# A change to a kernel

A Trainium2 kernel in raw Bass. Each change is traced through the code before it is run; then its result is given, and at the end why.

## The inputs

From the reference program:

~~~python
D_MODEL = 1024
BATCH = 1
SEQ = 256
DEPTH = 2
HEAD_DIM = 128
MOBA_HEADS = 4
RET_HEADS = 4
MOBA_BLOCK = 256
MOBA_TOPK = 3
MOBA_QCHUNK = 32
RET_CHUNK = 128
CONV_WIDTH = 3
PEER_HEADS = 8
PEER_NKEYS = 128
PEER_NEXPERTS = PEER_NKEYS * PEER_NKEYS
PEER_TOPK = 16
PEER_DKEY = 256
PEER_TOKCHUNK = 128
ROPE_THETA = 10000.0
EPS = 1e-6
N_EVEN = (DEPTH + 1) // 2
N_ODD = DEPTH // 2
MOBA_W = MOBA_HEADS * HEAD_DIM
RET_W = RET_HEADS * HEAD_DIM
EVEN_SPLITS = (MOBA_W, MOBA_W, MOBA_W, RET_W, RET_W, RET_W, RET_W)
EVEN_IN = sum(EVEN_SPLITS)
EVEN_OUT_IN = MOBA_W + RET_W
DEPTH_2 = 1
N_META = 16
BLOCK = 128
PAD_FRONT = BLOCK - N_META
HEAD_DIM_2 = 64
FOX_HEADS = 8
SWA_Q_HEADS = 8
SWA_KV_HEADS = 2
WINDOW = 128
N_BUCKETS = 32
MAX_DISTANCE = 128
D_FF = 2816
NEG = -1e30
FORGET_BIAS_INIT = 2.0
FOX_W = FOX_HEADS * HEAD_DIM_2
SWA_QW = SWA_Q_HEADS * HEAD_DIM_2
SWA_KVW = SWA_KV_HEADS * HEAD_DIM_2
D_IN = 3 * FOX_W + FOX_HEADS + SWA_QW + 2 * SWA_KVW + 2 * D_MODEL
def setup_inputs(seed=0):
    out = dict(first_inputs(seed))
    for name, value in second_inputs(seed + 1).items():
        if name != "x":
            out[name + "_2"] = value
    return out
def setup_inputs(seed=0):
    import zlib
    import numpy as np
    out = dict(_drawn_inputs(seed))
    spreads = {}
    factors = {'norm_ffn': 4.555,
     'forget_bias_2': 38.912,
     'fox_q_norm_2': 3.734,
     'fox_k_norm_2': 4.102,
     'swa_q_norm_2': 5.887,
     'swa_k_norm_2': 5.759,
     'swa_sinks_2': 8.0}
    for name, (base, spread) in spreads.items():
        noise = np.random.default_rng([zlib.crc32(name.encode()), seed]).standard_normal(out[name].shape)
        drawn = base * np.exp(spread * noise) if base else spread * noise
        out[name] = __import__('jax').numpy.asarray(drawn.astype(out[name].dtype))
    for name, factor in factors.items():
        out[name] = (out[name] * factor).astype(out[name].dtype)
    return out
~~~

## The kernel

This version passes the check below. Parts that the changes do not touch are left out, as marked.

~~~python
from contextlib import ExitStack
import numpy as np
import concourse.bass as bass
from concourse import mybir
ALU = mybir.AluOpType
ACT = mybir.ActivationFunctionType
AX = mybir.AxisListType
F32 = mybir.dt.float32
F32R = mybir.dt.float32r
F16 = mybir.dt.float16
U32 = mybir.dt.uint32
P = 128
D = 1024
K = D // P
S = 256
META = 16
# ... lines 17 to 19 left out
NT = S // P
# ... lines 21 to 23 left out
RING = 4
AHEAD = 2
HELD = 40
HALF = 64
NKEYS = 128
PH = 8
TOPK = 16
GATE_SCALE = 2.0 ** 15
CANDS = 4 * TOPK + 4 * (TOPK - 4)
CHUNKS = NKEYS
# ... lines 34 to 42 left out
for _j in range(1, 16):
# ... lines 44 to 62 left out
for _j in range(2, QK2):
    MIX_ITEMS += [("proj", _j), ("mean", _j - 1)]
# ... lines 65 to 68 left out
SEGMENTS = [("up", None, 0, 24), ("upcoef", None, 24, 16), ("pair", 0, 40, 40), ("pair", 40, 80, 8),
            ("down", 48, None, 16), ("upcoef", None, 88, 16), ("pair", 64, 104, 16), ("pair", 80, 120, 8),
            ("down", 88, None, 32), ("down", 120, None, 8)]
# ... lines 72 to 80 stand in the diff
          ("evenout", K)]
for _l in range(2):
    if _l == 1:
        STAGES += [("norm2", 1), ("odd", len(ODD_ITEMS)), ("oddout", K)]
    STAGES += [(f"norm{2 * _l + 1}", 1), (f"query{_l}", len(QUERY_ITEMS))]
    for _x, (_kind, _e, _h, _steps) in enumerate(SEGMENTS):
        if _x == 1:
            STAGES += [(f"turn{_l}", 2)]
# ... lines 89 to 93 left out
W0 = {}
_n = 0
for _name, _count in STAGES:
    W0[_name] = _n
    _n += _count
def plan_slots():
    slots, base = [], {}
    def linear(name, items, kinds, array, first=0):
        base[name] = len(slots)
        n = first
        for i, (kind, j) in enumerate(items):
# ... lines 105 to 110 left out
        base[name] = len(slots)
# ... lines 112 to 122 left out
        for x, (kind, e, h, steps) in enumerate(SEGMENTS):
# ... lines 124 to 134 left out
    for g in range(GATES):
        slots.append(("gate_in", g, D, ("gate", g)))
    base["branch"] = len(slots)
    for c in range(K):
        slots.append(("branch", c, D, ("item", W0["branch"] + 2 * c + 1)))
    out("mixout", "mix_out", [D])
    linear("ffn2", FFN_ITEMS, ("ffgate", "ffup"), "ffn2_in")
    out("ffn2out", "ffn2_out", ff_out)
    return slots, base
# ... lines 144 to 150 stand in the diff
for _name, _count in [("ident", P), ("rot", P), ("inv_d", P), ("inv_head", P), ("inv_half", P), ("iota", P),
                      ("causal", S), ("gains", 8 * K),
# ... lines 153 to 160 left out
        self.sem, self.n = sem, 0
    def up(self):
        self.n += 1
        return 1
def build(nc, a):
    with ExitStack() as ctx:
        def sb(name, shape, dt=F32):
            return ctx.enter_context(nc.sbuf_tensor(name, shape, dt))
# ... lines 169 to 178 left out
        desk = sb("desk", [P, 3 * 2 * (P + 4 * HALF)])
# ... lines 180 to 184 left out
        hot_second = [rows[:, b, 0:P, :] for b in range(3)] + [rstd[:, 0:2 * P].bitcast(F16).rearrange("p (e t) -> p e t", t=4)]
# ... lines 186 to 189 left out
        weighed = sb("weighed", [P, 2, 4, S], F32R)
        gate2 = [desk[:, 0:K * S].rearrange("p (k t) -> p k t", k=K), gate_b]
        picks = sb("picks", [P, 4, S], F16)
# ... lines 193 to 198 stand in the diff
        acc = ctx.enter_context(nc.psum_tensor("acc", [P, 4, 512], F32))
        work = ctx.enter_context(nc.psum_tensor("work", [P, 4, 512], F32))
# ... lines 201 to 203 left out
        ident, iota = cst("ident"), cst("iota")
# ... lines 205 to 208 left out
        def view(group, shape, arena=arena):
            n = int(np.prod(shape))
            at = used.get(group, 0)
            used[group] = at + n
            assert used[group] <= ARENA, group
            v = arena[:, at:at + n]
            names = "abcd"[:len(shape)]
            if len(shape) > 1:
                v = v.rearrange(f"p ({' '.join(names)}) -> p {' '.join(names)}",
                                **{x: s for x, s in zip(names[1:], shape[1:])})
            return v
# ... lines 220 to 234 left out
        u_pad = view("odd", [2, S + 2])
        y_tmp = view("odd", [2, 2, S])
# ... lines 237 to 255 stand in the diff
        coef = arena[:, HELD * S:].rearrange("p (t e) -> p t e", e=HALF)
        ff_hi, ff_lo = [view("ffn", [FC, TA], arena_parts) for _ in range(2)]
# ... lines 258 to 280 left out
        const_in, const2_in, keys_in = sem("const_in"), sem("const2_in"), sem("keys_in")
        landed = [sem(f"landed{r}") for r in range(RING)]
# ... lines 283 to 285 left out
        hi_ready, lo_ready = sem("hi_ready"), sem("lo_ready")
# ... lines 287 to 289 left out
        normed_ready, stream_ready = sem("normed_ready"), sem("stream_ready")
# ... lines 291 to 296 left out
        gate_diff_ready, gate_exp_ready, picks_ready = sem("gate_diff_ready"), sem("gate_exp_ready"), sem("picks_ready")
# ... lines 298 to 306 left out
        vec = Tally(sem("vec_step"))
# ... lines 308 to 322 left out
        def split_hi(act, n, i=0, slots=4, step=1):
            if n >= RING:
                act.wait_ge(*used_by_pe(n - RING, i, step))
            act.wait_ge(landed[n % RING], i * (16 * slots // RING) + 16 * (n // RING + 1))
            width = SLOTS[n][2]
            act.activation(ring_hi[:, n % RING, 0:width], ring[:, n % RING, 0:width], ACT.Copy).then_inc(hi_ready, 1)
        def split_lo(eng, n, i=0, slots=4):
            eng.wait_ge(hi_ready, i * slots + (n + 1))
            width = SLOTS[n][2]
            eng.tensor_tensor(ring_lo[:, n % RING, 0:width], ring[:, n % RING, 0:width], ring_hi[:, n % RING, 0:width].bitcast(F32), ALU.subtract).then_inc(lo_ready, 1)
# ... lines 333 to 346 left out
        def _(sp):
            def load(n):
                src, width = source(n)
                if n >= RING:
                    sp.wait_ge(lo_ready, n - RING + 1)
                sp.dma_start(ring[:, n % RING, 0:width], src).then_inc(landed[n % RING], 16)
            def expert_loads(l):
                for x, (kind, e, h, steps) in enumerate(SEGMENTS):
                    base, per = SLOT0[f"expert{l}.{x}"], 4 * SLOTS_OF[kind]
                    for q in range(per):
                        load(base + q)
                    with sp.Fori(0, steps // 4 - 1) as i:
                        for q in range(per, 2 * per):
                            n = base + q
                            array, index, _, _ = SLOTS[n]
                            sp.wait_ge(lo_ready, i * per + (n - RING + 1))
                            sp.dma_start(ring[:, n % RING, :], a[array][i * 4 + index]).then_inc(landed[n % RING], 16)
# ... lines 364 to 370 left out
            for l in range(2):
# ... lines 372 to 375 left out
                n += 2 * CHUNKS
# ... lines 377 to 381 left out
            sp.wait_ge(stored, 16)
        @block.gpsimd
# ... lines 384 to 396 stand in the diff
            pool.memset(forget[:, :, :], 0.0).then_inc(memset_done, 1)
            pool.wait_ge(memset_done, 3)
# ... lines 399 to 404 left out
            pool.wait_ge(lo_ready, HEAD_SLOTS[0])
# ... lines 406 to 408 left out
            pool.dma_start(a["scratch"].rearrange("q h d -> h q d"),
                           table_out[0:FOXH, :].unsqueeze(1).to_broadcast([FOXH, P, DTAB])).then_inc(table_stored, 16)
# ... lines 411 to 417 left out
        def _(pe):
# ... lines 419 to 426 left out
            def project(w, n, cols):
                width = cols.stop - cols.start
                wait_bank(pe, w)
                pe.wait_ge(lo_ready, n + 1)
# ... lines 431 to 433 left out
            def project_two(w, n, cols, norm):
# ... lines 435 to 437 left out
                pe.wait_ge(lo_ready, n + 2)
                for k in range(K):
                    pe.wait_ge(normed_ready, K * norm + k + 1)
# ... lines 441 to 444 left out
            def values(w, n, slots, tiles):
                wait_bank(pe, w)
                pe.wait_ge(lo_ready, n + slots)
# ... lines 448 to 475 left out
            def moba():
                w0 = W0["moba"]
                for i, (kind, u) in enumerate(MOBA_ITEMS):
# ... lines 479 to 489 left out
                    else:
                        h = u
                        for t in range(NT):
                            pe.wait_ge(*freed(w0 + MOBA_ITEMS.index(("turn", NT * h + t))))
# ... lines 494 to 497 left out
            def retention():
                w0, n = W0["ret"], SLOT0["ret"]
# ... lines 500 to 521 left out
            def linear(name, hi, lo, width, blocks=K):
                n = SLOT0[name]
                for c in range(K):
                    w = W0[name] + c
                    wait_bank(pe, w)
                    for k in range(blocks):
                        if k % K == 0:
                            pe.wait_ge(lo_ready, n + k // K + 1)
# ... lines 530 to 532 left out
            def peer(l):
                n = SLOT0[f"query{l}"]
                for i, (kind, j) in enumerate(QUERY_ITEMS):
                    w = W0[f"query{l}"] + i
                    if kind == "query":
# ... lines 538 to 540 left out
                            project(w, n, XS)
                        n += 1
                    else:
# ... lines 544 to 551 stand in the diff
                def up(n, w, i=0, slots=4, step=1, coef_item=None):
                    pe.wait_ge(bank_free[w % 4], i * step + w // 4)
                    pe.wait_ge(lo_ready, i * slots + (n + 1))
                    for k in range(K):
                        mm = product3(pe, work[:, w % 4, 0:S], n, k, normed_hi[:, k, XS], normed_lo[:, k, XS], k == 0, k == K - 1)
                        if coef_item is not None and k == K // 2 - 1:
                            coefficients(*coef_item, i)
                    mm.then_inc(bank_done[w % 4], 1)
                def down(n, e, i=0, slots=4):
                    pe.wait_ge(chunk_ready, i * 4 + (l * CHUNKS + e + 1))
                    pe.wait_ge(lo_ready, i * slots + (n + 1))
# ... lines 563 to 566 left out
                def coefficients(w, count, i=0, step=3):
                    pe.wait_ge(bank_free[w % 4], i * step + w // 4)
                    for b in range(2):
                        pe.wait_ge(hots_ready, i * 16 + (2 * count + b + 1))
                        for t in range(4):
                            y = 4 * b + t
                            for x in range(2):
                                at = (2 * count + b) % 4
                                mm = pe.matmul(work[:, w % 4, y * HALF:(y + 1) * HALF], hot_second[at][:, :, t], hot_gated[at][:, x, :, t], start=(x == 0), stop=(x == 1))
# ... lines 576 to 582 stand in the diff
                            pe.wait_ge(picks_ready, NT * l + t + 1)
# ... lines 584 to 593 stand in the diff
                            elif h is not None:
                                up(n, w0 + step * j, i, per, step)
                                n += 1
# ... lines 597 to 603 stand in the diff
                        with pe.Fori(0, (steps - head - tail) // 4) as i:
                            four(head, i)
                    if tail:
                        four(steps - tail, 0)
                    if kind == "upcoef":
                        built += S // 8
            def odd():
                project_two(W0["odd"], SLOT0["odd"], XS, 2)
# ... lines 612 to 619 left out
            def mix():
                w0, n = W0["mix"], SLOT0["mix"]
# ... lines 622 to 653 left out
            def half_gate(x, u):
# ... lines 655 to 657 left out
                if first:
                    if x and g % 2 == 0:
                        pe.wait_ge(gate_free, b + 1)
                    pe.wait_ge(lo_ready, n + 1)
# ... lines 662 to 665 left out
            def attend(name, n_before):
                w0 = W0[name]
# ... lines 668 to 671 left out
                for i, (kind, u) in enumerate(FOX_ITEMS):
                    w = w0 + i
                    h, t = u // NT, u % NT
                    keys = META + P * (t + 1)
# ... lines 676 to 693 left out
                    else:
# ... lines 695 to 699 left out
                        for t in range(NT):
                            keys = META + P * (t + 1)
# ... lines 702 to 750 left out
        def _(act):
# ... lines 752 to 774 left out
            def empty(w, dst, src, func=ACT.Copy):
                act.wait_ge(*done(w))
                act.activation(dst, src, func).then_inc(bank_free[w % 4], 1)
# ... lines 778 to 791 left out
            def softmax(items, w0, name, scores, n_before, width_of, turn_copy, beside=lambda u: None):
                for i, (kind, u) in enumerate(items):
                    w = w0 + i
                    if kind == "score":
                        act.wait_ge(scores_ready, n_before + u + 1)
                        row = scores[:, u % 4, 0:width_of(u)]
                        act.activation(row, row, ACT.Exp, bias=small[:, 8 + u % 4:9 + u % 4], accum_out=small[:, 12 + u % 4:13 + u % 4]).then_inc(exp_ready, 1)
# ... lines 799 to 801 left out
            def moba():
                w0 = W0["moba"]
                def turn_copy(w, u, i):
                    h, t = u // NT, u % NT
                    if h >= 2:
                        act.wait_ge(*done(w0 + MOBA_ITEMS.index(("mix", h - 2))))
# ... lines 808 to 824 left out
            def peer(l):
                n = SLOT0[f"query{l}"]
                for i, (kind, j) in enumerate(QUERY_ITEMS):
                    w = W0[f"query{l}"] + i
                    if kind == "query":
                        split_to(n)
# ... lines 831 to 840 stand in the diff
                        act.wait_ge(chunk_ready, i * 4 + (l * CHUNKS + h - HELD + 1))
                    else:
                        act.wait_ge(stream_ready, 2 * l + 1)
                    act.activation(hidden[:, bass.ds(i * 4 + h % HELD, 1), :].squeeze(1) if not isinstance(i, int) else hidden[:, h % HELD, :],
                                   work[:, w % 4, 0:S], ACT.Gelu).then_inc(bank_free[w % 4], 1)
                def store_coef(w, at, i=0, step=3):
# ... lines 847 to 854 stand in the diff
                            act.activation(gate_rest[:, t * P:(t + 1) * P], work[:, w % 4, 2 * P:3 * P], ACT.Copy, scale=GATE_SCALE)
                            act.activation(picks[:, 0:2, t * P:(t + 1) * P], work[:, w % 4, 0:2 * P].rearrange("p (x q) -> p x q", x=2), ACT.Copy).then_inc(bank_free[w % 4], 1)
                    w0, base, slots, step = W0[f"expert{l}.{x}"], SLOT0[f"expert{l}.{x}"], SLOTS_OF[kind], ITEMS_OF[kind]
                    if kind == "upcoef" and x > 1:
# ... lines 859 to 864 stand in the diff
                            if kind == "upcoef":
                                store_coef(w0 + step * j + 1, 16 * j, i)
                            if h is not None:
                                gelu(w0 + step * j, h + j, i, step)
                            if kind == "upcoef":
                                store_coef(w0 + step * j + 2, 16 * j + 8, i)
                    four(0, 0)
# ... lines 872 to 880 stand in the diff
                ahead[0] = SLOT0[f"expert{l}.{len(SEGMENTS) - 1}"] + SEGMENTS[-1][3] + AHEAD
            def odd():
                for i, (kind, c) in enumerate(ODD_ITEMS):
                    split_to(SLOT0["odd"] + i)
# ... lines 885 to 898 left out
            def mix():
                w0, n = W0["mix"], SLOT0["mix"]
                for i, (kind, j) in enumerate(MIX_ITEMS):
# ... lines 902 to 907 left out
                    if kind == "forget":
# ... lines 909 to 911 left out
                        act.activation(forget[0:FOXH, 3, :], forget[0:FOXH, 2, :], ACT.Exp, scale=-1.0).then_inc(own.sem, own.up())
                        act.wait_ge(own.sem, own.n)
                        act.activation(forget[0:FOXH, 4, :], forget[0:FOXH, 3, :], ACT.Ln, bias=1.0).then_inc(forget_out, 1)
                    elif kind == "proj":
# ... lines 916 to 919 left out
                        if j >= 2:
                            act.wait_ge(*done(w0 + MIX_ITEMS.index(("mean", j - 2))))
# ... lines 922 to 938 left out
            def attend(name, n_before):
                w0 = W0[name]
                fox = name == "fox"
                def turn_copy(w, u, i):
                    h, t = u // NT, u % NT
                    if h >= 2:
                        act.wait_ge(*done(w0 + FOX_ITEMS.index(("mix", h - 2))))
# ... lines 946 to 980 left out
        def _(dve):
            def step():
                dve.wait_ge(vec.sem, vec.n)
# ... lines 984 to 1027 left out
            def soft_rows(items, name, scores, n_before, addend, scale, width_of, sink, out, beside=lambda u: None):
                w0 = W0[name]
                normalised = [0]
                def normalise_to(last):
                    while normalised[0] <= last:
# ... lines 1033 to 1038 left out
                        dve.tensor_scalar(row, row, total, None, ALU.mult).then_inc(probs_ready, 1)
                        normalised[0] += 1
                for i, (kind, u) in enumerate(items):
# ... lines 1042 to 1044 left out
                    if kind == "score":
                        normalise_to(u - 2)
                        if u >= 4:
                            dve.wait_ge(*done(w0 + items.index(("turn", u - 4))))
                        dve.wait_ge(*done(w))
                        dve.scalar_tensor_tensor(row, work[:, w % 4, 0:n], scale, addend(u), ALU.mult, ALU.add).then_inc(bank_free[w % 4], 1)
# ... lines 1051 to 1058 left out
                        dve.tensor_reduce(small[:, 8 + u % 4:9 + u % 4], row, AX.X, ALU.max, negate=True).then_inc(scores_ready, 1)
# ... lines 1060 to 1065 left out
            def moba():
                def out(w, h):
# ... lines 1068 to 1070 left out
                    dve.wait_ge(*freed(W0["ret"] + RET_ITEMS.index(("gate", h))))
                    dve.tensor_tensor(ret1[:, h, :], ret1[:, h, :], silu1[:, h, :], ALU.mult).then_inc(vec.sem, vec.up())
# ... lines 1073 to 1076 left out
            def retention():
                n = SLOT0["ret"]
                for i, (kind, h) in enumerate(RET_ITEMS):
# ... lines 1080 to 1083 left out
                    elif kind == "mean":
# ... lines 1085 to 1087 left out
                        dve.tensor_tensor(ret1[:, h, :], ret1[:, h, :], retms[:, h, :], ALU.mult).then_inc(vec.sem, vec.up())
                        step()
                    elif kind == "inner":
# ... lines 1091 to 1093 left out
                        dve.tensor_tensor(inner1[:, h % 2, :], work[:, w % 4, 0:384], decay[:, h, :], ALU.mult).then_inc(vec.sem, vec.up())
# ... lines 1095 to 1097 left out
            def residual(name, n, cols, scale=1.0, slots=1):
                width = cols.stop - cols.start
                for c in range(K):
# ... lines 1101 to 1103 left out
                    dve.scalar_tensor_tensor(stream[:, c, cols], work[:, w % 4, 0:width], scale, stream[:, c, cols], ALU.mult, ALU.add).then_inc(bank_free[w % 4], 1)
# ... lines 1105 to 1107 left out
            def top16(dst, at, src, tmp, n):
                for r in range(n):
                    ins = dve.max(dst(r)[:, 0:8], src(r))
                ins.then_inc(vec.sem, vec.up())
                step()
                for r in range(n):
                    dve.max_index(at(r)[:, 0:8], dst(r)[:, 0:8], src(r))
                    ins = dve.match_replace(tmp(r), dst(r)[:, 0:8], src(r), -3.0e38)
                ins.then_inc(vec.sem, vec.up())
                step()
                for r in range(n):
                    ins = dve.max(dst(r)[:, 8:16], tmp(r))
                ins.then_inc(vec.sem, vec.up())
                step()
                for r in range(n):
# ... lines 1123 to 1137 stand in the diff
                        part_shape = [P, PH, rows, width]
                        dve.tensor_tensor(part, hp[:, :, 0, i0:i0 + rows].unsqueeze(3).to_broadcast(part_shape),
# ... lines 1140 to 1145 stand in the diff
                    step()
                    dve.tensor_copy(psum8[:, t, 1, :], top[:, :, 0]).then_inc(vec.sem, vec.up())
                    step()
                    dve.tensor_tensor(top, top, psum8[:, t, 1, :].unsqueeze(2).to_broadcast([P, PH, TOPK]), ALU.subtract).then_inc(gate_diff_ready, 1)
# ... lines 1150 to 1156 stand in the diff
                    step()
                    for x in range(2):
                        dve.scalar_tensor_tensor(pair_ab[:, 2 + x, :], pair_f[:, 2, :], float(TOPK), pair_ab[:, x, :], ALU.is_ge, ALU.mult).then_inc(vec.sem, vec.up())
                    step()
# ... lines 1161 to 1176 stand in the diff
                    dve.reciprocal(psum8[:, t, 0, :], psum8[:, t, 0, :]).then_inc(vec.sem, vec.up())
                    step()
                    dve.tensor_tensor(gate, gate, psum8[:, t, 0, :].unsqueeze(2).to_broadcast([P, PH, TOPK]), ALU.mult).then_inc(picks_ready, 1)
# ... lines 1180 to 1185 stand in the diff
                step()
                dve.tensor_tensor(picks[:, 3, :], gate_rest, picks[:, 2, :], ALU.subtract).then_inc(vec.sem, vec.up())
                step()
                c0 = l * CHUNKS
                def one_hots(count, tok, h0, w, i, pace=3):
                    for b in range(2):
                        if w is not None:
# ... lines 1193 to 1197 left out
                        at = (2 * count + b) % 4
                        first, second = hot_first[at], hot_second[at]
                        dve.tensor_tensor(first, keys4[:, h0:h0 + HALF, :], of(0, 1).to_broadcast([P, HALF, 4]), ALU.is_equal).then_inc(hots_used, 1)
                        dve.tensor_tensor(second, keys4[:, :, :], of(1, 1).to_broadcast([P, P, 4]), ALU.is_equal)
                        dve.wait_ge(hots_used, i * 16 + (2 * count + b + 1))
                        shape = [P, 2, HALF, 4]
                        dve.tensor_tensor(hot_gated[at], first.unsqueeze(1).to_broadcast(shape), of(2, 2).unsqueeze(2).to_broadcast(shape), ALU.mult).then_inc(hots_ready, 1)
                def weigh(e, i):
# ... lines 1206 to 1211 left out
                    at = 2 * (c0 + e)
                    dve.tensor_tensor(product[:, e % 2, :], hid, co, ALU.mult).then_inc(coef_read, 1)
                    dve.wait_ge(coef_read, i * 8 + (at + 1))
                    dve.tensor_copy(weighed[:, 0, e % 4, :], product[:, e % 2, :]).then_inc(coef_read, 1)
                    dve.wait_ge(coef_read, i * 8 + (at + 2))
                    dve.tensor_tensor(weighed[:, 1, e % 4, :], product[:, e % 2, :], weighed[:, 0, e % 4, :].bitcast(F32), ALU.subtract).then_inc(chunk_ready, 1)
                built = l * 2 * S // 8
                for x, (kind, e, h, steps) in enumerate(SEGMENTS):
                    if x == 0:
# ... lines 1221 to 1228 stand in the diff
                    if x in (2, 6):
                        for b in range(4):
                            dve.wait_ge(*freed(w0 - 4 + b))
                    elif kind == "upcoef" and (l or x > 1):
                        dve.wait_ge(chunk_ready, c0 + h0)
                    elif e is not None:
                        last = max(W0[f"expert{l}.{z}"] + (c - h2) * ITEMS_OF[kind2] for z, (kind2, _, h2, steps2) in enumerate(SEGMENTS)
                                   if h2 is not None for c in range(e, e + steps) if h2 <= c < h2 + steps2)
                        for b in range(4):
                            dve.wait_ge(*freed(last - b))
                    def four(at, i):
                        for j in range(at, at + 4):
                            if e is not None:
                                weigh(e + j, i)
                            for y in range(slots):
                                n = base + j * slots + lead + y
                                if kind != "upcoef" and n >= base + lead + (x == 4):
                                    split_lo(dve, n, i, 4 * slots)
                            if kind == "upcoef":
                                for y in range(2):
                                    if y:
                                        split_lo(dve, base + j + lead, i)
                                    w = w0 + pace * (j - 1) + 1 + y if j else None
                                    one_hots(built + 2 * j + y, 16 * j + 8 * y, h0, w, i)
# ... lines 1253 to 1258 left out
                dve.wait_ge(chunk_used, c0 + CHUNKS)
                for k in range(K):
                    dve.tensor_tensor(stream[:, k, XS], stream[:, k, XS], acc[:, k // 2, (k % 2) * S:(k % 2 + 1) * S], ALU.add).then_inc(stream_block, 1)
                dve.wait_ge(stream_block, K * (l + 1))
                dve.engine_nop().then_inc(stream_ready, 1)
            def odd():
# ... lines 1265 to 1268 left out
                for i, (kind, c) in enumerate(ODD_ITEMS):
# ... lines 1270 to 1272 left out
                    if kind == "value":
# ... lines 1274 to 1277 left out
                        dve.tensor_tensor(u_pad[:, b, 2:S + 2], work[:, w % 4, 0:S], cg[:, b, :], ALU.mult).then_inc(bank_free[w % 4], 1)
                        step()
                        dve.wait_ge(*freed(w))
                        dve.tensor_scalar(y_tmp[:, b, 0, :], u_pad[:, b, 0:S], conv[:, 0, c:c + 1], None, ALU.mult).then_inc(vec.sem, vec.up())
                        step()
                        dve.scalar_tensor_tensor(y_tmp[:, b, 1, :], u_pad[:, b, 1:S + 1], conv[:, 1, c:c + 1], y_tmp[:, b, 0, :], ALU.mult, ALU.add).then_inc(vec.sem, vec.up())
                        step()
                        dve.scalar_tensor_tensor(y_tmp[:, b, 0, :], u_pad[:, b, 2:S + 2], conv[:, 2, c:c + 1], y_tmp[:, b, 1, :], ALU.mult, ALU.add).then_inc(vec.sem, vec.up())
                        step()
                    elif kind == "bgate":
                        dve.wait_ge(*done(w))
                        dve.tensor_tensor(y_tmp[:, b, 1, :], work[:, w % 4, 0:S], y_tmp[:, b, 0, :], ALU.mult).then_inc(bank_free[w % 4], 1)
                        dve.wait_ge(*freed(w))
                        parts(c, slice(0, S), y_tmp[:, b, 1, :], zy_ready, z2_hi, z2_lo)
            def feed_forward(x, cols):
                width = cols.stop - cols.start
                for i, (kind, c) in enumerate(FFN_ITEMS):
                    split_to(SLOT0[f"ffn{x}"] + i)
                    if kind == "ffup":
# ... lines 1297 to 1299 left out
                        dve.tensor_tensor(ff_hid[:, c % 2, 0:width], work[:, w % 4, 0:width], ff_silu[:, c % 2, 0:width], ALU.mult).then_inc(bank_free[w % 4], 1)
                        dve.wait_ge(*freed(w))
                        parts(c, cols, ff_hid[:, c % 2, 0:width], ff_ready, ff_hi, ff_lo)
            def mix():
                w0, n = W0["mix"], SLOT0["mix"]
                dve.wait_ge(const2_in, 16 * 8)
                for i, (kind, j) in enumerate(MIX_ITEMS):
# ... lines 1307 to 1312 left out
                    if kind == "forget":
                        dve.wait_ge(*done(w))
                        dve.tensor_scalar(forget[0:FOXH, 1, :], work[0:FOXH, w % 4, 0:TA], small[0:FOXH, 4:5], None, ALU.add).then_inc(bank_free[w % 4], 1)
# ... lines 1316 to 1322 left out
                        dve.tensor_tensor_scan(forget[0:FOXH, 0, :], forget[0:FOXH, 6, :], forget[0:FOXH, 7, :], 0.0, ALU.add, ALU.add).then_inc(forget_ready, 1)
                    elif kind == "mean":
# ... lines 1325 to 1328 left out
                        dve.scalar_tensor_tensor(qk2[:, j, 0:width], qk2raw[:, j % 2, 0:width], cst("headgain")[:, j:j + 1], ms, ALU.mult, ALU.mult).then_inc(qk2_ready, 1)
# ... lines 1330 to 1351 left out
            def branch():
                for c in range(K):
# ... lines 1354 to 1357 left out
                    for x in range(2):
                        dve.wait_ge(*done(w + x))
                        dve.tensor_tensor(mix_t[:, b, x, :], work[:, (w + x) % 4, 0:S], gate2[x][:, c, :], ALU.mult).then_inc(bank_free[(w + x) % 4], 1)
                    for x in range(2):
                        dve.wait_ge(*freed(w + x))
                    dve.tensor_tensor(mix_y[:, b, :], mix_t[:, b, 0, :], mix_t[:, b, 1, :], ALU.add).then_inc(vec.sem, vec.up())
                    step()
# ... lines 1365 to 1370 stand in the diff
            dve.wait_ge(x_in, 16)
            norm(0, XS)
# ... lines 1373 to 1398 left out
def fixed_arrays():
# ... lines 1400 to 1407 left out
    c["iota"] = np.tile(np.arange(P, dtype=f), (P, 1))
# ... lines 1409 to 1492 left out
~~~

## The check

Each version is built for the chip and then run in the instruction-level simulator with its race detector on. The run must end, and the outputs must be finite and agree with the reference within bounds. A version can fail by a data race, a semaphore race, a deadlock, NaN or inf, wrong values, a read of memory that it has not written, or a refusal by the build. The simulator fills memory that was never written with NaN and refuses most reads of bytes that still belong to an earlier tile.

## Change 1, to the kernel above

~~~diff
--- before.py
+++ after.py
@@ -72,9 +72,9 @@
 QUERY_ITEMS = []
 for _j in range(16):
     QUERY_ITEMS.append(("query", _j))
-    if _j and _j % 4 == 0:
-        QUERY_ITEMS += [("score", (t, _j // 4 - 1)) for t in range(NT)]
-QUERY_ITEMS += [("score", (t, 3)) for t in range(NT)]
+    if _j and _j % 2 == 0:
+        QUERY_ITEMS += [("score", (t, _j // 2 - 1)) for t in range(NT)]
+QUERY_ITEMS += [("score", (t, PH - 1)) for t in range(NT)]
 ITEMS_OF = {"up": 1, "upcoef": 3, "pair": 1, "down": 0}
 SLOTS_OF = {"up": 1, "upcoef": 1, "pair": 2, "down": 1}
 STAGES = [("norm0", 1), ("even", len(EVEN_ITEMS)), ("ret", len(RET_ITEMS)), ("moba", len(MOBA_ITEMS)),
@@ -144,7 +144,8 @@
 SLOTS, SLOT0 = plan_slots()
 POOL_SLOTS = []
 for _l in range(2):
-    POOL_SLOTS.append(range(SLOT0[f"query{_l}"] + AHEAD, SLOT0[f"expert{_l}.1"] + 1))
+    _u = SLOT0[f"expert{_l}.0"]
+    POOL_SLOTS += [range(SLOT0[f"query{_l}"] + AHEAD, _u + 3), range(_u + 4, _u + 7), range(_u + 14, _u + 17)]
 HEAD_SLOTS = range(SLOT0["mix"] + AHEAD, SLOT0["mix"] + QK2)
 CONST = {}
 _n = 0
@@ -193,6 +194,7 @@
         gate_rest = rstd[:, 0:S]
         keys4 = sb("keys4", [P, NKEYS, 4], F16)
         small = sb("small", [P, 16])
+        ranks = sb("ranks", [P, TOPK, 4], F16)
         with nc.sbuf_tensor("arena", [P, ARENA], F32) as arena:
             pass
         arena_parts = sb("arena_parts", [P, ARENA], F32R)
@@ -237,19 +239,19 @@
         z2_hi, z2_lo = [view("odd", [K, S], arena_parts) for _ in range(2)]
         used["peer"] = HELD * S
         query = view("peer", [16, S])
-        sub = view("peer", [8, 512])
-        sub2 = view("peer", [512])
+        sub = view("peer", [PH, NT, 2, NKEYS])
+        sub2 = view("peer", [NT, 2, NKEYS])
         best = view("peer", [NT, 16, TOPK])
         best_at = view("peer", [NT, 16, TOPK])
-        best_f = view("peer", [NT, 16, TOPK])
+        best_f = view("peer", [NT * 16 * TOPK // 2]).bitcast(F16).rearrange("p (t x r h) -> p t x r h", t=NT, x=2, r=TOPK)
         cand = view("peer", [PH, TOPK * TOPK])
         cand2 = view("peer", [PH, TOPK * TOPK])
-        eq = cand.rearrange("p h (i r) -> p (h i) r", r=TOPK)
-        ev = cand2.rearrange("p h (i r) -> p (h i) r", r=TOPK)
+        rank_hot = cand.rearrange("p h n -> p (h n)")[:, 0:PH * TOPK * TOPK // 2].bitcast(F16).rearrange("p (r n) -> p r n", r=TOPK)
+        rank_key = cand.rearrange("p h n -> p (h n)")[:, PH * TOPK * TOPK // 2:].bitcast(F16).rearrange("p (r n) -> p r n", r=TOPK)
         pair = view("peer", [NT, PH * TOPK])
         pair_at = view("peer", [PH * TOPK])
         pair_ab = cand2.rearrange("p h n -> p (h n)")[:, 0:4 * PH * TOPK].rearrange("p (x k) -> p x k", x=4)
-        pair_f = view("peer", [4, PH * TOPK])
+        pair_f = view("peer", [4 * PH * TOPK // 2]).bitcast(F16).rearrange("p (x n) -> p x n", x=4)
         chosen = view("peer", [NT, 3, PH * TOPK])
         psum8 = view("peer", [NT, 2, PH])
         hidden = arena[:, 0:HELD * S].rearrange("p (h t) -> p h t", t=S)
@@ -384,13 +386,11 @@
         def _(pool):
             pool.memset(eps_col, EPS).then_inc(memset_done, 1)
             for x, slots in enumerate(POOL_SLOTS):
-                pool.wait_ge(normed_ready, K * (2 * x + 2))
-                pool.dma_start(desk[:, 0:16 * NKEYS], a[f"subkey{x}"]).then_inc(keys_in, 16)
+                if x % 3 == 0:
+                    pool.wait_ge(normed_ready, K * (2 * (x // 3) + 2))
+                    pool.dma_start(desk[:, 0:16 * NKEYS], a[f"subkey{x // 3}"]).then_inc(keys_in, 16)
                 pool.wait_ge(lo_ready, slots[0])
-                with pool.Fori(0, len(slots) // RING) as i:
-                    for q in range(RING):
-                        split_lo(pool, slots[q], i)
-                for n in slots[len(slots) - len(slots) % RING:]:
+                for n in slots:
                     split_lo(pool, n)
             pool.wait_ge(stream_ready, 5)
             pool.memset(table[:, :], NEG).then_inc(memset_done, 1)
@@ -544,8 +544,8 @@
                         t, g = j
                         wait_bank(pe, w)
                         pe.wait_ge(keys_in, 16 * (l + 1))
-                        for y in range(4):
-                            hp = 4 * g + y
+                        for y in range(2):
+                            hp = 2 * g + y
                             pe.wait_ge(*freed(W0[f"query{l}"] + QUERY_ITEMS.index(("query", hp))))
                             mm = pe.matmul(work[:, w % 4, y * P:(y + 1) * P], query[:, hp, t * P:(t + 1) * P], sub_keys[:, hp, :], start=True, stop=True)
                         mm.then_inc(bank_done[w % 4], 1)
@@ -576,7 +576,8 @@
                         mm.then_inc(*((hots_read, 1) if b == 0 else (bank_done[w % 4], 1)))
                 built = l * 2 * S // 8
                 for x, (kind, e, h, steps) in enumerate(SEGMENTS):
-                    if x == 1:
+                    w0, base, per, step = W0[f"expert{l}.{x}"], SLOT0[f"expert{l}.{x}"], 4 * SLOTS_OF[kind], ITEMS_OF[kind]
+                    def turn_picks():
                         for t in range(NT):
                             w = W0[f"turn{l}"] + t
                             wait_bank(pe, w)
@@ -584,10 +585,11 @@
                             for y in range(3):
                                 mm = pe.transpose(work[:, w % 4, y * P:(y + 1) * P], chosen[:, t, y, :], ident)
                             mm.then_inc(bank_done[w % 4], 1)
-                    w0, base, per, step = W0[f"expert{l}.{x}"], SLOT0[f"expert{l}.{x}"], 4 * SLOTS_OF[kind], ITEMS_OF[kind]
                     def four(at, i):
                         for j in range(at, at + 4):
                             n = base + j * SLOTS_OF[kind]
+                            if x == 0 and j == steps - 1:
+                                turn_picks()
                             if kind == "upcoef":
                                 up(n, w0 + step * j, i, per, step, (w0 + step * j + 1, built + 2 * j))
                                 coefficients(w0 + step * j + 2, built + 2 * j + 1, i)
@@ -597,7 +599,7 @@
                             if e is not None:
                                 down(n, e + j, i, per)
                     head = 4 if e == 0 else 0
-                    tail = 4 if e is not None and e + steps == CHUNKS else 0
+                    tail = 4 if x == 0 or e is not None and e + steps == CHUNKS else 0
                     if head:
                         four(0, 0)
                     if steps - head - tail:
@@ -831,10 +833,10 @@
                         n += 1
                         empty(w, query[:, j, :], work[:, w % 4, 0:S])
                     else:
-                        empty(w, sub[:, 4 * j[0] + j[1], :], work[:, w % 4, :])
+                        empty(w, sub[:, j[1], j[0], :, :], work[:, w % 4, 0:2 * NKEYS].rearrange("p (x e) -> p x e", x=2))
                 def gate_exp(t):
                     act.wait_ge(gate_diff_ready, NT * l + t + 1)
-                    act.activation(chosen[:, t, 2, :], pair[:, t, :], ACT.Exp).then_inc(gate_exp_ready, 1)
+                    act.activation(chosen[:, t, 2, :].rearrange("p (k h) -> p h k", h=PH), pair[:, t, :].rearrange("p (h k) -> p h k", k=TOPK), ACT.Exp).then_inc(gate_exp_ready, 1)
                 def gelu(w, h, i=0, step=1):
                     act.wait_ge(bank_done[w % 4], i * step + (w // 4 + 1))
                     if h >= HELD:
@@ -847,8 +849,7 @@
                     act.wait_ge(bank_done[w % 4], i * step + (w // 4 + 1))
                     act.activation(arena[:, bass.ds(i * (64 * HALF) + (HELD * S + at * HALF), 8 * HALF)], work[:, w % 4, :], ACT.Copy, scale=1.0 / GATE_SCALE).then_inc(bank_free[w % 4], 1)
                 for x, (kind, e, h, steps) in enumerate(SEGMENTS):
-                    if x == 1:
-                        gate_exp(1)
+                    def store_picks():
                         for t in range(NT):
                             w = W0[f"turn{l}"] + t
                             act.wait_ge(*done(w))
@@ -859,6 +860,8 @@
                         act.wait_ge(chunk_ready, l * CHUNKS + HALF)
                     def four(at, i):
                         for j in range(at, at + 4):
+                            if x == 0 and j == steps - 1:
+                                store_picks()
                             for y in range(slots):
                                 n = base + j * slots + AHEAD + y
                                 split_hi(act, n, i, 4 * slots, step)
@@ -872,9 +875,10 @@
                     if x == 0:
                         four(4, 0)
                         gate_exp(0)
-                        four(8, 0)
-                        with act.Fori(0, steps // 4 - 3) as i:
-                            four(12, i)
+                        for at in (8, 12, 16):
+                            four(at, 0)
+                        gate_exp(1)
+                        four(20, 0)
                     else:
                         with act.Fori(0, steps // 4 - 1) as i:
                             four(4, i)
@@ -1123,15 +1127,20 @@
                     ins = dve.max_index(at(r)[:, 8:16], dst(r)[:, 8:16], tmp(r))
                 return ins
             def choose(l):
+                u0 = SLOT0[f"expert{l}.0"]
+                def weights(n):
+                    if any(n - 1 in r for r in POOL_SLOTS):
+                        dve.wait_ge(lo_ready, n)
+                    split_lo(dve, n)
                 u32 = lambda v: v.bitcast(U32)
-                for g in range(4):
+                for g in range(PH):
                     for t in range(NT):
                         dve.wait_ge(*freed(W0[f"query{l}"] + QUERY_ITEMS.index(("score", (t, g)))))
-                        top16(lambda r: best[:, t, 4 * g + r, :], lambda r: u32(best_at[:, t, 4 * g + r, :]),
-                              lambda r: sub[:, 4 * t + g, r * P:(r + 1) * P], lambda r: sub2[:, r * P:(r + 1) * P], 4).then_inc(vec.sem, vec.up())
-                        step()
+                    top16(lambda r: best[:, r // 2, 2 * g + r % 2, :], lambda r: u32(best_at[:, r // 2, 2 * g + r % 2, :]),
+                          lambda r: sub[:, g, r // 2, r % 2, :], lambda r: sub2[:, r // 2, r % 2, :], 4).then_inc(vec.sem, vec.up())
+                    step()
                 for t in range(NT):
-                    dve.tensor_copy(best_f[:, t, :, :], u32(best_at[:, t, :, :])).then_inc(vec.sem, vec.up())
+                    dve.tensor_copy(best_f[:, t, :, :, :], u32(best_at[:, t, :, :]).rearrange("p (h x) r -> p x r h", x=2)).then_inc(vec.sem, vec.up())
                     hp = best[:, t, :, :].rearrange("p (h x) k -> p h x k", x=2)
                     for lo, i0, rows, width in ((0, 0, 4, TOPK), (4 * TOPK, 4, TOPK - 4, 4)):
                         part = cand[:, :, lo:lo + rows * width].rearrange("p h (i j) -> p h i j", j=width)
@@ -1140,6 +1149,8 @@
                                           hp[:, :, 1, 0:width].unsqueeze(2).to_broadcast(part_shape), ALU.add).then_inc(vec.sem, vec.up())
                     shape = [P, PH, TOPK, TOPK]
                     step()
+                    weights(u0 + (3, 13)[t])
+                    left = iter(range(u0 + (7, 17)[t], u0 + (13, 24)[t]))
                     top = pair[:, t, :].rearrange("p (h k) -> p h k", k=TOPK)
                     at = pair_at.rearrange("p (h k) -> p h k", k=TOPK)
                     top16(lambda r: top[:, r, :], lambda r: u32(at[:, r, :]), lambda r: cand[:, r, 0:CANDS], lambda r: cand2[:, r, 0:CANDS], PH).then_inc(vec.sem, vec.up())
@@ -1150,7 +1161,8 @@
                     for y, (op, amount) in enumerate(((ALU.logical_shift_right, 4), (ALU.bitwise_and, TOPK - 1), (ALU.logical_shift_right, 2), (ALU.bitwise_and, 3))):
                         dve.tensor_scalar(u32(pair_ab[:, y, :]), u32(pair_at), amount, None, op).then_inc(vec.sem, vec.up())
                     step()
-                    dve.tensor_copy(pair_f[:, :, :], u32(pair_ab[:, :, :])).then_inc(vec.sem, vec.up())
+                    weights(next(left))
+                    dve.tensor_copy(pair_f.rearrange("p x (k h) -> p x k h", h=PH), u32(pair_ab[:, :, :]).rearrange("p x (h k) -> p x k h", h=PH)).then_inc(vec.sem, vec.up())
                     step()
                     dve.scalar_tensor_tensor(pair_ab[:, 0, :], pair_f[:, 2, :], 4.0 - TOPK, pair_f[:, 0, :], ALU.add, ALU.subtract).then_inc(vec.sem, vec.up())
                     dve.tensor_tensor(pair_ab[:, 1, :], pair_f[:, 3, :], pair_f[:, 1, :], ALU.subtract).then_inc(vec.sem, vec.up())
@@ -1161,16 +1173,24 @@
                     dve.tensor_tensor(pair_f[:, 0:2, :], pair_f[:, 0:2, :], pair_ab[:, 2:4, :], ALU.add).then_inc(vec.sem, vec.up())
                     step()
                     for x in range(2):
-                        ranks = iota[:, 0:TOPK].unsqueeze(1).to_broadcast([P, PH * TOPK, TOPK])
-                        dve.tensor_tensor(eq[:, :, :], pair_f[:, x, :].unsqueeze(2).to_broadcast([P, PH * TOPK, TOPK]), ranks, ALU.is_equal).then_inc(vec.sem, vec.up())
+                        shape = [P, TOPK, PH * TOPK // 4, 4]
+                        dve.tensor_tensor(rank_hot.rearrange("p r (n f) -> p r n f", f=4), pair_f[:, x, :].rearrange("p (n f) -> p n f", f=4).unsqueeze(1).to_broadcast(shape),
+                                          ranks[:, :, :].unsqueeze(2).to_broadcast(shape), ALU.is_equal).then_inc(vec.sem, vec.up())
                         step()
-                        keys = best_f[:, t, :, :].rearrange("p (h x) k -> p h x k", x=2)[:, :, x, :]
-                        dve.tensor_tensor(ev[:, :, :].rearrange("p (h k) r -> p h k r", k=TOPK), eq[:, :, :].rearrange("p (h k) r -> p h k r", k=TOPK),
-                                          keys.unsqueeze(2).to_broadcast(shape), ALU.mult).then_inc(vec.sem, vec.up())
+                        weights(next(left))
+                        shape = [P, TOPK, TOPK, PH]
+                        dve.tensor_tensor(rank_key.rearrange("p r (k h) -> p r k h", h=PH), rank_hot.rearrange("p r (k h) -> p r k h", h=PH),
+                                          best_f[:, t, x, :, :].unsqueeze(2).to_broadcast(shape), ALU.mult).then_inc(vec.sem, vec.up())
                         step()
-                        dve.tensor_reduce(chosen[:, t, x, :], ev[:, :, :], AX.X, ALU.add).then_inc(vec.sem, vec.up())
+                        weights(next(left))
+                        for n in (8, 4, 2):
+                            dve.tensor_tensor(rank_key[:, 0:n, :], rank_key[:, 0:n, :], rank_key[:, n:2 * n, :], ALU.add).then_inc(vec.sem, vec.up())
+                            step()
+                        dve.tensor_tensor(chosen[:, t, x, :], rank_key[:, 0, :], rank_key[:, 1, :], ALU.add).then_inc(vec.sem, vec.up())
                         step()
-                    gate = chosen[:, t, 2, :].rearrange("p (h k) -> p h k", k=TOPK)
+                        if t or not x:
+                            weights(next(left))
+                    gate = chosen[:, t, 2, :].rearrange("p (k h) -> p h k", h=PH)
                     dve.wait_ge(gate_exp_ready, NT * l + t + 1)
                     dve.tensor_reduce(psum8[:, t, 0, :], gate, AX.X, ALU.add).then_inc(vec.sem, vec.up())
                     step()
@@ -1180,6 +1200,7 @@
             def peer(l):
                 split_to(SLOT0[f"query{l}"])
                 choose(l)
+                split_lo(dve, SLOT0[f"expert{l}.1"])
                 for t in range(NT):
                     dve.wait_ge(*freed(W0[f"turn{l}"] + t))
                 dve.tensor_copy(picks[:, 2, :], gate_rest).then_inc(vec.sem, vec.up())
@@ -1221,8 +1242,6 @@
                         continue
                     w0, base, slots, pace = W0[f"expert{l}.{x}"], SLOT0[f"expert{l}.{x}"], SLOTS_OF[kind], ITEMS_OF[kind]
                     h0 = 0 if x == 1 else HALF
-                    if x == 1:
-                        dve.wait_ge(lo_ready, base + 1)
                     lead = 1 if x in (1, 4, 5) else AHEAD
                     if x in (2, 6):
                         split_lo(dve, base + 1)
@@ -1365,6 +1384,7 @@
                     parts(c, XS, mix_y[:, b, :], branch_ready)
             dve.wait_ge(const_in, 16)
             dve.tensor_copy(keys4[:, :, :], iota.unsqueeze(2).to_broadcast([P, NKEYS, 4]))
+            dve.tensor_copy(ranks[:, :, :], iota[:, 0:TOPK].unsqueeze(2).to_broadcast([P, TOPK, 4]))
             for x in normed_parts:
                 dve.memset(x[:, K * TA:].bitcast(F32), 0.0)
             split_to(-1)
~~~

### Trace

1. Hunks in order.
 - `QUERY_ITEMS`: score items become (t, g) with g in 0..7, which shifts later W0 numbers.
 - `POOL_SLOTS`: three ranges per layer.
 - New F16 tensor `ranks`, 128 bytes per partition.
 - Peer views: `sub`, `sub2` reshaped; `best_f`, `pair_f` become F16; `rank_hot`, `rank_key` laid over `cand`.
 - Pool loop unrolled, key DMA on `x % 3 == 0`.
 - PE scores: two matmuls per bank.
 - PE: `turn_picks` moved before item 23 of segment 0, tail of 4.
 - ACT: sub copy, permuted `gate_exp`, `store_picks` moved, loops unrolled.
 - DVE: `choose` rewritten with `weights`, a split of expert.1's first slot, one wait removed, `ranks` filled.

2. Score items. At `_j`=2 the pair g=0 is added, needing queries 0 and 1; at 14 g=6 is added; the end adds g=7. PE takes `hp = 2 * g + y` and waits for each query to be freed. Two matmuls fill columns 0..255 of the bank, and ACT reads exactly `work[:, w % 4, 0:2 * NKEYS]`. It writes `sub[:, g, t, :, :]`, [2,128] on both sides. DVE waits for both t before reading `sub[:, g, r // 2, r % 2, :]`, storing at best row 2g+x. Writer and reader agree.

3. Does every slot get exactly one low-part split? Let u = SLOT0 of expert.0; segment 0 has 24 steps, so expert.1 starts at u+24. Pool takes query+AHEAD..u+2, u+4..u+6, u+14..u+16. For t=0 DVE takes u+3, then `left` = u+7..u+12, six slots. Calls to `next(left)`: one before the pair copy, three for x=0, two for x=1 because `if t or not x` is false: six. For t=1: u+13, then u+17..u+23, seven slots; calls 1+3+3 = 7. Then u+24 through the new split. Full cover, no StopIteration. Segment 1 has lead 1, so its first own split is base+1.

4. Could increments of `lo_ready` from Pool and DVE overlap? DVE at u+3: u+2 is in a Pool range, so it waits for lo_ready u+3, all slots through u+2. Pool at the second range waits for u+4, DVE's increment. DVE at u+7 waits for u+7. Pool waits for u+14 after DVE's u+13. DVE at u+17 waits for u+17. Each handover is chained. The removed `dve.wait_ge(lo_ready, base + 1)` protected against Pool's last slot, which DVE now produces itself. Closed.

5. Pool list indices: x=0 and x=3 issue the keys for layers 0 and 1, waits K*2 and K*4, as before. PE waits for keys_in 16*(l+1). Six ranges give exactly two DMAs.

6. Is there a cycle around `gate_exp`? ACT splits j+2 and gelus j. By the end of four(4) it has split u+9 and needs item 7, hence low slot u+7. DVE raises gate_diff for t=0 before weights(u+7), then performs u+7, u+8, u+9, whose high parts ACT makes at j=5,6,7. weights(u+10) needs ACT j=8, after gate_exp(0), already enabled. weights(u+12) needs j=10, after gelu 9, after low u+9. DVE then waits for gate_exp_ready, already passed. For t=1: weights(u+13) needs ACT j=11, after gelu 10: available. gate_exp(1) stands after j=19, needing low u+19; DVE has signalled the difference and gone through u+17, u+18, u+19, whose highs come at j=15..17. weights(u+22) needs j=20 after gate_exp(1). weights(u+23) needs j=21 after gelu 20. No cycle.

7. The turn. Turn items are numbered w0+24 and w0+25 but now issued before w0+23. Do bank counters break? `wait_bank` of w0+24 waits for item w0+20 freed, and w0+25 for w0+21; item w0+23 lies in another bank. Each bank's own order is still ascending on PE and on ACT, where `store_picks` precedes gelu 23. PE loop: (24-0-4)//4 = 5 trips cover 0..19, the tail covers 20..23, and inside the loop j is 0..3, so the turn is emitted once. picks_ready=2 needs weights(u+23), thus ACT j=21, available with PE past item 21. DVE's u+24 needs ACT j=22, whose gelu 21 is available. ACT's next split, u+25, comes after the turn and concerns item w0+21, done.

8. ACT writes `gate_rest` in rstd earlier. Its use for this norm precedes `choose` on DVE, and picks_ready is raised in `choose`; that chain orders the write.

9. Views. `best_f`: 256 F32 words give 512 F16 = 2*2*16*8. `pair_f`: 256 words give 4*128. `rank_hot`: 1024 words give 16*128; `rank_key` takes the other 1024 of cand's 2048. `pair_ab` is in cand2, so it is disjoint. The peer total shrinks by 512 words. `ranks` is allocated before both arena tensors, so their alias stays; 128 bytes is small growth.

10. Values. Candidate indices reach 111, ranks 15 and keys 127; F16 holds them exactly. `pair_f` is copied to (k h); the later `pair_ab` rows are computed from it, hence also (k h). rank_hot[r,n] compares pair_f[n] with r on [16,32,4]. rank_key multiplies [r,k,h] by best_f [r,h] broadcast over k, and best_f came from "(h x) r -> x r h". Halvings 8, 4, 2 and the last add sum 16 rows, one nonzero. `gate_exp` writes exp of (h k) into (k h), and `gate` views it as h k, so psum8 has 8 heads. The 128 rows are permuted alike in keys and gates; the contraction over them does not care.

11. Same-engine hazards. The Trainium skill's VectorE page warns that DRAIN does not make a same-engine read-after-write safe. Every halving has `step()`; rank_hot→rank_key and rank_key→add have one too. Rewriting cand for t=1 follows the last step. `ranks` carries no increment, but incremented and waited DVE operations follow it, on a strict FIFO queue, long before its first read. It is filled after const_in by a copy over all 16x4 elements.

12. Legality. All new DVE operands are SBUF, at most three free dims, F16 outputs from elementwise operations, not reductions. Bitcasts start on whole words. Lines 984 to 1027, holding the DVE `split_to`, are left out; nothing printed contradicts them.

13. Forecast: no fault found. The riskiest access is the shared `lo_ready` handover, closed by `if any(n - 1 in r for r in POOL_SLOTS)` and `pool.wait_ge(lo_ready, slots[0])`. The early turn is next, closed by the per-bank order. A pass is expected.

Verdict before the run: it passes the check (chance of passing: 85 in 100).

### Result

The version passed the check. It also gave the right result on a Trainium2 chip.

## Why change 1 passed

A near version failed with a semaphore race:

~~~text
SemaphoreRace: DVE (I-20152) increments semaphore 121:lo_ready from 55 to 56 and is not ordered after SP (I-26658)'s wait for it >= 54, which can be met by Pool (I-1866) (incremented it to 54) and also by this update: on hardware the wait may pass after either.
~~~

From that version to this one:

~~~diff
--- before.py
+++ after.py
@@ -1130,5 +1130,5 @@
                 u0 = SLOT0[f"expert{l}.0"]
                 def weights(n):
-                    if not any(n - 1 in r for r in POOL_SLOTS):
+                    if any(n - 1 in r for r in POOL_SLOTS):
                         dve.wait_ge(lo_ready, n)
                     split_lo(dve, n)
@@ -1183,6 +1183,5 @@
                                           best_f[:, t, x, :, :].unsqueeze(2).to_broadcast(shape), ALU.mult).then_inc(vec.sem, vec.up())
                         step()
-                        if t or not x:
-                            weights(next(left))
+                        weights(next(left))
                         for n in (8, 4, 2):
                             dve.tensor_tensor(rank_key[:, 0:n, :], rank_key[:, 0:n, :], rank_key[:, n:2 * n, :], ALU.add).then_inc(vec.sem, vec.up())
~~~

The weakest point is `lo_ready`, one counter that Pool and DVE raise in turn. With u the first slot of expert.0, Pool owns slots through u+2, u+4 to u+6 and u+14 to u+16; DVE owns those between, up to u+24. In `weights`, `if any(n - 1 in r for r in POOL_SLOTS)` makes DVE wait for count n before it splits the first slot after each Pool range: u+3, u+7 and u+17. In the other direction, `pool.wait_ge(lo_ready, slots[0])` does it.

The near version had `if not any`, which drops exactly those three waits. `hi_ready` does not order DVE behind Pool's low-part split. So DVE's update could also meet SP's wait for 54, which Pool's update was meant to meet. This rule is the message's. SP could then reload a ring buffer that Pool still reads. If u is 52, which the left-out slot plan does not confirm, slot u+1 gives 54 and slot u+3 gives 55 to 56, so the update is likely the split of u+3.

The near version also skipped one `next(left)` at t=0, x=1: five calls for six slots, u+12 left unsplit. DVE's wait for u+13 would then stand at u+12 and likely hang; no run shows that.

The trace in hindsight. The forecast was right. Step 4 decided it: it follows every handover between Pool and DVE from u+3 to u+17 with the count each waits for, and step 3 recounts six and seven `left` slots. Step 8 ("Its use for this norm precedes `choose` on DVE") rests on left-out lines, and step 12 says that the DVE `split_to` is not printed. The result settles both doubts, and the early turn of step 7, as far as the check and the chip run reach.

To carry over. When two engines raise one semaphore in turn, check at each handover that the next engine's increment is ordered after the other's last one, as by a wait for its count, or after the waits that this last one is meant to meet, and count the calls that consume a shared slot list on every branch.
